# A change to a kernel

A Trainium2 kernel in raw Bass. Each change is traced through the code before it is run; then its result is given, and at the end why.

## The inputs

From the reference program:

~~~python
D_MODEL = 1024
BATCH = 1
SEQ = 512
DEPTH = 1
N_META = 16
N_HEADS = 8
HEAD_DIM = 128
ATTN_WIDTH = N_HEADS * HEAD_DIM
N_IDX_HEADS = 8
IDX_DIM = 64
TOPK_MAX = 256
CONV_WIDTH = D_MODEL
CONV_K = 3
D_FF = ((8 * D_MODEL // 3 + 255) // 256) * 256
Q_BLOCK = 128
EPS = 1e-6
IDX_SCALE = (N_IDX_HEADS ** -0.5) * (IDX_DIM ** -0.5)
_PROJ_SIZES = [ATTN_WIDTH, ATTN_WIDTH, ATTN_WIDTH,
               N_IDX_HEADS * IDX_DIM, IDX_DIM, N_IDX_HEADS,
               CONV_WIDTH, CONV_WIDTH, CONV_WIDTH,
               D_MODEL, D_MODEL]
PROJ_WIDTH = int(sum(_PROJ_SIZES))
PROJ_SPLITS = [int(s) for s in np.cumsum(_PROJ_SIZES)[:-1]]
CHUNK = 64
MIX = D_MODEL
W_LRU = MIX // 2
LRU_BLOCKS = 8
LRU_BW = W_LRU // LRU_BLOCKS
LRU_C = 8.0
CONV_A = 4
SB_HEADS = 4
SB_DH = MIX // 4 // SB_HEADS
SB_W = SB_HEADS * SB_DH
DF_HEADS = 4
DF_DV = MIX // 4 // DF_HEADS
DF_DQK = DF_DV // 2
DF_W = DF_HEADS * DF_DV
D_FF_2 = ((8 * D_MODEL // 3 + 255) // 256) * 256
CONV_FF = 3
def setup_inputs(seed=0):
    out = dict(first_inputs(seed))
    for name, value in second_inputs(seed + 1).items():
        if name != "x":
            out[name + "_2"] = value
    return out
def setup_inputs(seed=0):
    import zlib
    import numpy as np
    out = dict(_drawn_inputs(seed))
    spreads = {}
    factors = {'norm_ffn_g': 3.501,
     'norm1_g_2': 3.212,
     'conv_a_b_2': 8.476,
     'b_rgate_2': 35.903,
     'b_igate_2': 33.338,
     'lam_k1_2': 8.0,
     'subln_g_2': 28.665,
     'norm2_g_2': 11.413,
     'conv_ff_b_2': 23.593,
     'final_g_2': 22.953}
    for name, (base, spread) in spreads.items():
        noise = np.random.default_rng([zlib.crc32(name.encode()), seed]).standard_normal(out[name].shape)
        drawn = base * np.exp(spread * noise) if base else spread * noise
        out[name] = __import__('jax').numpy.asarray(drawn.astype(out[name].dtype))
    for name, factor in factors.items():
        out[name] = (out[name] * factor).astype(out[name].dtype)
    return out
~~~

## The kernel

This version passes the check below. Parts that the changes do not touch are left out, as marked.

~~~python
from contextlib import ExitStack
import numpy as np
import concourse.bass as bass
from concourse import mybir
F32 = mybir.dt.float32
F32R = mybir.dt.float32r
I32 = mybir.dt.int32
ALU = mybir.AluOpType
ACT = mybir.ActivationFunctionType
AX = mybir.AxisListType
P = 128
D = 1024
KC = D // P
T = 512
META = 16
N = T + META
WIDE = 576
HALF = N // 2
CONV_AT = META - 4
CONV_HALF = (N - CONV_AT) // 2
# ... lines 21 to 26 stand in the diff
KEPT_BUSY = 18
ROUNDS = (TOPK + PADS) // 8
IDX_SCALE = (IDX_HEADS ** -0.5) * (IDX_DIM ** -0.5)
ATT_SCALE = P ** -0.5
EPS = 1e-6
FF = 2816
FFC = FF // P
GROUPS = [(0, 8), (8, 8), (16, 6)]
DF_SCALE = 32 ** -0.5
SB_SCALE = 64 ** -0.5
LAM_INIT = 0.8 - 0.6 * float(np.exp(-0.3 * 0))
SLOPES = [2.0 ** (-8.0 * (h + 1) / 4) for h in range(4)]
GELU_C = float(np.sqrt(2.0 / np.pi))
GELU_ROOT = float(np.sqrt(0.044715))
HIDDEN = -1e30
TAKEN = -3e38
SENTINEL = 3e38
C_Q, C_K, C_V, C_QI, C_KI, C_CU, C_CB, C_CC, C_GA, C_GB = 0, 1024, 2048, 3072, 3584, 3656, 4680, 5704, 6728, 7752
STAGES = [("ki", 1, "act"), ("qi", 4, "act"), ("q", 8, "act"), ("k", 8, "act"), ("v", 8, "act"),
          ("cu", 8, "act"), ("cc", 8, "dve"), ("gates", 24, "both"), ("co", 8, "dve"), ("ao", 8, "dve"), ("wo", 8, "dve"),
# ... lines 47 to 50 left out
FIRST, COUNT, OWNER, LETGO = {}, {}, {}, {}
CREDIT = 2
_p, _n = 0, {"act": CREDIT, "dve": CREDIT}
for _name, _count, _owner in STAGES:
    FIRST[_name], COUNT[_name], OWNER[_name] = _p, _count, _owner
    LETGO[_name] = dict(_n)
    if _owner == "both":
# ... lines 58 to 73 left out
EXT = [META + P * (b + 1) for b in range(QB)]
# ... lines 75 to 80 left out
def two_blocks(nc, x, meta_tokens, norm_mix_g, w_in, w_attn_out, conv_w, w_conv_out, w_out, norm_ffn_g, w_gate,
# ... lines 82 to 84 left out
    with ExitStack() as ctx:
# ... lines 86 to 88 left out
        def region(nbytes):
            at = top[0]
# ... lines 91 to 107 left out
        ident = solo("ident", [P, P])
# ... lines 109 to 113 left out
        VEC = solo("VEC", [P, 3, P])
# ... lines 115 to 120 left out
        NMX = solo("NMX", [P, 2])
        RS = solo("RS", [P, 2])
        RINV = solo("RINV", [P, 4])
# ... lines 124 to 130 left out
        KT = place(r_b, "KT", [P, HEADS, N])
        V = place(r_b, "V", [P, 5, D])
# ... lines 133 to 137 left out
        AH = place(rb3, "AH", [P, KC, T], F32R)
        AL = place(rb3, "AL", [P, KC, T], F32R)
# ... lines 140 to 148 left out
        QT = place(r_q, "QT", [P, HEADS, T])
# ... lines 150 to 180 left out
        S = place(r_s, "S", [P, QB, PADS + N])
# ... lines 182 to 197 left out
        LT = place(rt3, "LT", [P, 2, N])
        CT = place(rt3, "CT", [P, 2, T])
        PT = place(rt3, "PT", [P, 2, 5 * P])
        QS = place(rt3, "QS", [P, 2, P])
        YS = place(rt3, "YS", [P, 2, P])
# ... lines 203 to 227 left out
        XH = place(r_operand, "XH", [P, KC, WIDE], F32R)
        XL = place(r_operand, "XL", [P, KC, WIDE], F32R)
# ... lines 230 to 234 left out
        PS = ctx.enter_context(nc.psum_tensor("PS", [P, 8, BANK], F32))
        PJ = PS[:, 0:4, :].rearrange("p (s h) n -> p s h n", s=2)
        PX, PB = PS[:, 4:6, :], PS[:, 6:8, :]
        PB6, PB7 = PS[:, 6, :], PS[:, 7, :]
# ... lines 239 to 241 left out
        TURNED_Y, TAIL_P = PJ[:, 0, 1, :], PJ[:, 1, 1, :]
# ... lines 243 to 252 left out
        PX_flat = PX[:, :, :].rearrange("p a n -> p (a n)")
# ... lines 254 to 260 left out
        freed = {"act": sem("freed_act"), "dve": sem("freed_dve")}
# ... lines 262 to 283 left out
        a_hi, a_lo = sem("a_hi"), sem("a_lo")
# ... lines 285 to 292 left out
        qs_ready, qk_done, logits_ready, max_ready = sem("qs_ready"), sem("qk_done"), sem("logits_ready"), sem("max_ready")
        exp_done, rinv_ready, p_turned, pt_ready = sem("exp_done"), sem("rinv_ready"), sem("p_turned"), sem("pt_ready")
        pv_done, ys_ready, y_turned, y_ready = sem("pv_done"), sem("ys_ready"), sem("y_turned"), sem("y_ready")
# ... lines 296 to 333 left out
        def halves(kc=KC):
            return range(kc // 2), range(kc // 2, kc)
        def conv_cols(c):
            return U[:, bass.ds(c, 1), CONV_AT:N].rearrange("p o (a n) -> p (o a) n", a=2)
        A_USE, B_USE = {}, {}
# ... lines 339 to 347 left out
        def _(sp):
# ... lines 349 to 363 left out
            def rows(at, tile, src, n):
# ... lines 365 to 485 left out
        def _(pe):
            mm = nc.tensor.matmul
# ... lines 488 to 491 left out
            def panel(name, i, at, rhs, ready, wide=0, rows=P, kc=KC, ks=None, owner=None, fresh=False):
                s, w_at = slot_of(name, i), weights_of(name, i)
                rh, rl = rhs
                ks = range(kc) if ks is None else ks
                if ks[0] == 0:
                    pe.wait_ge(w_ready, at + (FIRST[name] + 1))
                    who = owner or OWNER[name]
                    if owner is None:
                        back = 3 if name in FOUR_DEEP and not fresh else 1
                        pe.wait_ge(freed[who], at + (LETGO[name][who] - back))
                parts = [(WH, rh), (WL, rh), (WH, rl)]
                last = None
                for k in ks:
                    for n, (w, a) in enumerate(parts):
                        if ready is not None and n == 0 and k == kc - 1:
                            pe.wait_ge(a_hi if ready[0] is a_lo else b_hi, ready[1] + k + 1)
                        elif ready is not None and (n == 0 or n == 2 and k == kc - 1):
                            pe.wait_ge(ready[0], ready[1] + k + 1)
                        st, sp_ = k == 0 and n == 0, k == kc - 1 and n == 2
                        if wide:
                            for h in range(2):
                                into = PX if name == "ki" else PJ[:, s]
                                last = mm(into[0:rows, h, 0:wide], w[:, w_at, k, 0:rows], a[:, k, h * wide:(h + 1) * wide], start=st, stop=sp_)
                        else:
                            last = mm(bank_of(name, i)[0:rows], w[:, w_at, k, 0:rows], a[:, k, :], start=st, stop=sp_)
                if ks[-1] == kc - 1:
                    last.then_inc(panel_done, 1)
# ... lines 519 to 526 left out
            def entered(name):
                if OWNER[ORDER[ORDER.index(name) - 1]] != OWNER[name]:
                    pe.wait_ge(freed[last_owner(name)], LETGO[name][last_owner(name)])
            def stage(name, rhs, ready, late=0, sums=None, then=None, together=False, head=None, kc=KC, **kw):
                enter(name)
                first = 0
                prev = ORDER[ORDER.index(name) - 1]
                fresh = name in FOUR_DEEP and prev not in FOUR_DEEP and OWNER[prev] == OWNER[name]
                if together:
                    for k in range(kc):
                        for p in range(2):
                            panel(name, p, p, rhs, ready, kc=kc, ks=[k], owner="here")
                    panel(name, 2, 2, rhs, ready, kc=kc, ks=halves(kc)[0])
                    sums()
                    panel(name, 2, 2, rhs, ready, kc=kc, ks=halves(kc)[1])
                    panel(name, 3, 3, rhs, ready, kc=kc)
                    first = SLOTS
                if head:
                    for p in range(SLOTS):
                        panel(name, p, p, rhs, ready, kc=kc, **kw)
                        if p == 0:
                            head()
                    first = SLOTS
                if late:
                    early, rest = range(kc - late), range(kc - late, kc)
                    for p in range(2):
                        panel(name, p, p, rhs, ready, kc=kc, ks=early, fresh=fresh, **kw)
                    if sums:
                        sums()
                    for p in range(2):
                        panel(name, p, p, rhs, ready, kc=kc, ks=rest, **kw)
                    if then:
                        then()
                    for p in range(2, SLOTS):
                        panel(name, p, p, rhs, ready, kc=kc, **kw)
                    first = SLOTS
                turns = (COUNT[name] - first) // SLOTS
                if turns == 1:
                    for j in range(SLOTS):
                        if first == 0 and j == 1:
                            entered(name)
                        panel(name, first + j, first + j, rhs, ready, kc=kc, fresh=fresh and first == 0 and j < 2, **kw)
                elif turns:
                    assert not fresh or first
                    with pe.Fori(0, turns) as i:
                        for j in range(SLOTS):
                            if first == 0 and j == 1:
                                entered(name)
                            panel(name, j, i * SLOTS + (first + j), rhs, ready, kc=kc, **kw)
# ... lines 576 to 579 left out
            a_x = (XH[:, :, META:N], XL[:, :, META:N])
            a_conv = (XH[:, :, CONV_AT:N], XL[:, :, CONV_AT:N])
            a_t = (AH[:, :, :], AL[:, :, :])
            b_t = (BH[:, :, :], BL[:, :, :])
            mix = (a_lo, A_USE["mix"])
# ... lines 585 to 589 left out
            for k in range(KC):
                if k == 2:
                    pe.wait_ge(gain_loaded, 16)
                    nc.tensor.transpose(EARLY[:, P:P + KC], VR[V_MIX:V_MIX + KC, 0, :], ident[0:KC, 0:KC]).then_inc(gain_turned, 1)
# ... lines 594 to 597 left out
                if k == KC - 1:
# ... lines 599 to 601 left out
                    mm(RSTD_MIX, ones[:], DG[:, 0:T], start=True, stop=True).then_inc(mix_turned, 1)
                    mm(RSTD_META, ones[0:META, :], DG[0:META, T:N], start=True, stop=True).then_inc(mix_turned, 1)
# ... lines 604 to 636 left out
            pe.wait_ge(freed["act"], LETGO["qi"]["act"])
            for b in range(QB):
                last = nc.tensor.transpose(PB6[:, b * 8:b * 8 + 8], WIT[64:72, META + b * P:META + (b + 1) * P], ident[64:72, 64:72])
            last.then_inc(wq_done, 1)
            def index_product(n):
# ... lines 642 to 647 left out
                last = mm(dst[:, 0:min(EXT[b], BANK)], lhs, KI[r:r + 64, 0:min(EXT[b], BANK)], start=True, stop=True)
                if EXT[b] > BANK:
                    last = mm(dst[:, BANK:EXT[b]], lhs, KI[r:r + 64, BANK:EXT[b]], start=True, stop=True)
# ... lines 651 to 654 left out
            for h in range(2 * COUNT["q"]):
                panel("q", h // 2, h // 2, a_x, mix, ks=halves()[h % 2])
                if h == 0:
                    pe.wait_ge(freed["act"], LETGO["q"]["act"])
# ... lines 659 to 661 left out
                    index_product(n)
            stage("k", a_wide, mix, wide=HALF)
            pe.wait_ge(relu_done, QB * IDX_HEADS)
            def v_panel(par, c):
                panel("v", par, c, a_wide, mix, wide=HALF)
            def v_turn(par, c):
                pe.wait_ge(freed["act"], c + (LETGO["v"]["act"] + 1))
                pe.wait_ge(v_ready, c + 1)
                for t in range(4):
                    nc.tensor.transpose(PX[:, 0, t * P:(t + 1) * P], VTT[:, par, t * P:(t + 1) * P], ident[:])
                nc.tensor.transpose(PX[0:META, 1, 0:P], VTT[:, par, T:N], ident[:]).then_inc(v_turned, 1)
            for c in range(HEADS):
                v_panel(c, c)
                if c >= 1:
                    v_turn((c - 1) % 2, c - 1)
            stage("cu", a_conv, mix, wide=CONV_HALF, head=lambda: v_turn(1, HEADS - 1))
# ... lines 678 to 736 stand in the diff
            for g, (c0, n) in enumerate(GROUPS):
                stage(f"gu{g}", b_t, (b_lo, B_USE["ffn"]), late=g == 0, sums=lambda: late_sum("ffn"))
                stage(f"dn{g}", a_t, (a_lo, A_USE[f"act{g}"]), late=1, kc=n)
            n1 = (b_lo, B_USE["n1"])
            def between_sums():
                pe.wait_ge(ss_added["n1"], KC + 2)
                mm(PX[:, 0, 0:T], ones[:], SS[:], start=True, stop=True)
                mm(PX[:, 1, 0:T], ones[:], SSB[:], start=True, stop=True).then_inc(ss_summed["n1"], 1)
            stage("xa", b_t, n1, late=1, then=between_sums)
            pe.wait_ge(small_loaded, 16 * (6 + 4))
            pe.wait_ge(rt_ready["n1"], 2)
            for c in range(COUNT["dqk"]):
                panel("dqk", c, c, b_t, n1)
                pe.wait_ge(xc_ready, c + 1)
                if c >= 1:
                    pe.wait_ge(rg_tanh, 2 * c)
                for g in range(2):
                    mm(RGATE[g], WR[:, g, c, :], XC[:, c, :], start=True, stop=True).then_inc(rg_done, 1)
            def turn_values(j):
                pe.wait_ge(freed["dve"], LETGO[("dv", "sv")[j // 2]]["dve"] + j % 2 + 1)
                if j >= 2:
                    pe.wait_ge(df_o, 2 * DF_PAIRS - 4 + 2 * (j - 2))
                for t in range(QB):
                    last = nc.tensor.transpose(V_TURN[j][:, t * P:(t + 1) * P], VT2[:, j % 2, t * P:(t + 1) * P], ident[:])
                last.then_inc(v2_turned, 1)
            def sb_logits(c):
                pe.wait_ge(freed["dve"], LETGO["sqk"]["dve"] + 4)
                if c == 0:
                    pe.wait_ge(df_o, len(DF_UNITS))
                    pe.wait_ge(v2_ready, 4)
                    pe.wait_ge(a_lo, M2["df1"])
                else:
                    pe.wait_ge(a_lo, M2["sb1"])
                for i in SB_SEGS:
                    for h in range(2):
                        r = 64 * h
                        last = mm(SB_SET[h][:, SBO[i]:SBO[i] + SBW[i]], SQK[r:r + 64, 2 + c, i * P:(i + 1) * P], SQK[r:r + 64, c, i * P:T],
# ... lines 774 to 792 left out
            def df_scores(d):
                n, b = DF_UNITS[2 * d]
                if d == 0:
                    pe.wait_ge(freed["dve"], LETGO["dv"]["dve"])
# ... lines 797 to 923 left out
        def _(act):
# ... lines 925 to 940 left out
            for h in range(2):
                act.wait_ge(x_loaded[h], 16)
                for t in range(2):
                    go(SQX[:, h, t], XR[:, t, h * T:(h + 1) * T], ACT.Square, accum_out=small[:, 64 + 5 * h + t:65 + 5 * h + t]).then_inc(sq_act, 1)
                if h == 0:
                    act.wait_ge(gain_turned, 1)
                    go(VEC[:, 0, V_MIX:V_MIX + KC], EARLY[:, P:P + KC], ACT.Copy).then_inc(gain_ready, 1)
                    residual_rows(0)
            act.wait_ge(sq_total, 1)
            go(small[:, 79:84], small[:, 74:79], ACT.Sqrt, bias=eps_t[:], scale=1.0 / D).then_inc(root_ready, 1)
            residual_rows(1)
            act.wait_ge(rstd_mix, 1)
            for t in range(2, QB):
                go(DG[:, t * P:(t + 1) * P], ident[:], ACT.Copy, scale=small[:, 84 + t:85 + t]).then_inc(dg_act, 1)
# ... lines 955 to 958 left out
            go(XH[:, :, 0:META], META_NORMED, ACT.Copy).then_inc(meta_hi, 1)
# ... lines 960 to 968 left out
            def after(name, at):
                act.wait_ge(panel_done, at + (FIRST[name] + 1))
            after("ki", 0)
            go(cols(KI[0:64, :], N), PX[0:64, :, 0:HALF], ACT.Copy).then_inc(ki_ready, 1)
            go(cols(WIT[64:72, :], N), PX[64:72, :, 0:HALF], ACT.Copy).then_inc(freed["act"], 1)
            act.wait_ge(ki_ready, 1)
            act.dma_start(KI[64:128, :], KI[0:64, :]).then_inc(ki_twin, 16)
            def copies(name, dst, wide=False):
                with act.Fori(0, COUNT[name] // 2) as i:
                    for j in range(2):
                        s = slot_of(name, j)
                        after(name, i * 2 + j)
                        if wide:
                            go(cols(dst(i * 2 + j), N), PJ[:, s, :, 0:HALF], ACT.Copy).then_inc(freed["act"], 1)
                        else:
                            go(dst(i * 2 + j), PJ[:, s, 0, :], ACT.Copy).then_inc(freed["act"], 1)
# ... lines 985 to 987 left out
            for t in (1, 2):
                last = go(VEC[:, t, 0:4 * FFC], PB7[:, t * P:t * P + 4 * FFC], ACT.Copy)
            last.then_inc(vec_ready, 1)
            per_half = QB * IDX_HEADS // (2 * COUNT["q"])
            for h in range(2 * COUNT["q"]):
                for n in range(h * per_half, (h + 1) * per_half):
                    E = EXT[n // IDX_HEADS]
# ... lines 995 to 998 left out
                if h % 2 == 1:
                    after("q", h // 2)
                    go(QT[:, h // 2], PJ[:, slot_of("q", h // 2), 0, :], ACT.Copy).then_inc(freed["act"], 1)
            copies("k", lambda c: pick(KT, c), wide=True)
            def v_copy(par, c):
                after("v", c)
                go(cols(VTT[:, par, :], N), PJ[:, slot_of("v", par), :, 0:HALF], ACT.Copy).then_inc(freed["act"], 1)
            def v_values(c):
                act.wait_ge(v_turned, c + 1)
                at = bass.ds(c * P, P)
                go(V[:, 0:4, at], PX[:, 0, :].rearrange("p (t d) -> p t d", t=4), ACT.Copy)
                go(V[0:META, 4, at], PX[0:META, 1, 0:P], ACT.Copy).then_inc(v_ready, 1)
            act.wait_ge(v_padded, 1)
            v_copy(0, 0)
            with act.Fori(0, HEADS // 2 - 1) as i:
                v_copy(1, i * 2 + 1)
                v_values(i * 2)
                v_copy(0, i * 2 + 2)
                v_values(i * 2 + 1)
            v_copy(1, HEADS - 1)
            v_values(HEADS - 2)
            v_values(HEADS - 1)
            act.wait_ge(cl_ready, 1)
            go(small[:, 4:8], small[:, 0:4], ACT.Exp, scale=-1.0).then_inc(cl_exp, 1)
            act.wait_ge(lam_sum, 1)
            go(small[:, 42:44], small[:, 40:42], ACT.Exp).then_inc(lam_e, 1)
            with act.Fori(0, COUNT["cu"] // 2) as i:
# ... lines 1026 to 1080 stand in the diff
            for g, w in enumerate((w_rgate, w_igate)):
                for r in range(2):
                    act.dma_start(WR[64 * r:64 * r + 64, g, :, 64 * r:64 * r + 64],
                                  w[0].rearrange("(c r) i o -> r i c o", r=2)[r]).then_inc(small_loaded, 16)
            with act.Fori(0, 4) as i:
                for j in range(2):
                    act.wait_ge(mixed_ready, i * 2 + (j + 1))
                    go(pick(AH, i * 2 + j), pick(GB, i * 2 + j), ACT.Copy).then_inc(a_hi, 1)
            def feed(norm_name, stage_name, gain, dst, hi, per=1):
                with act.Fori(0, KC // 2) as i:
                    for j in range(2):
                        c = i * 2 + j
                        if per == 1:
                            act.wait_ge(freed["dve"], c + (LETGO[stage_name]["dve"] + 1))
                        elif j == 0:
                            act.wait_ge(freed["dve"], i + (LETGO[stage_name]["dve"] + 1))
                        if dst is not None:
                            act.sem_inc(act_seen, 1)
                            go(pick(dst, c), pick(H, c), ACT.Identity, bias=zero_t[:], scale=VEC[:, 0, bass.ds(c + gain, 1)]).then_inc(hi, 1)
# ... lines 1100 to 1102 left out
            def root(name):
                act.wait_ge(ss_summed[name], 1)
                go(ROOT[:], PX[:, 0, 0:T], ACT.Sqrt, bias=eps_t[:], scale=1.0 / D).then_inc(rt_ready[name], 1)
            feed("ffn", "wo", V_FFN, BH, b_hi)
            root("ffn")
            for g, (c0, n) in enumerate(GROUPS):
                name = f"gu{g}"
                with act.Fori(0, n // 2) as i:
                    for j in range(2):
                        q = i * 2 + j
                        act.wait_ge(gate_scaled, q + (c0 + 1))
                        go(SG[:, j], T1[:, j], ACT.Tanh, scale=0.5).then_inc(tanh_ready, 1)
                        act.wait_ge(ff_step, q + (c0 + 1))
                        act.sem_inc(act_seen, 1)
                        go(pick(AH, q), T2[:, j], ACT.Copy).then_inc(a_hi, 1)
            with act.Fori(0, KC // 2) as i:
                for j in range(2):
                    c = i * 2 + j
                    act.wait_ge(freed["dve"], c + (LETGO["dn2"]["dve"] + 1))
                    act.sem_inc(act_seen, 1)
                    go(pick(BH, c), pick(H, c), ACT.Identity, bias=zero_t[:], scale=GF1[:, bass.ds(c, 1)]).then_inc(b_hi, 1)
# ... lines 1124 to 1126 left out
                    go(SQB[:, j], pick(H, c), ACT.Square, scale=VEC[:, 0, bass.ds(c + V_FIN, 1)]).then_inc(sq_ready["n1"], 1)
            act.wait_ge(fin_ms, 1)
            go(ROOT[:], R[:], ACT.Sqrt, bias=eps2_t[:], scale=1.0 / D).then_inc(rt_ready["n1"], 1)
            go(RF[:], PX[:, 0, 0:T], ACT.Sqrt, bias=eps_t[:], scale=1.0 / D).then_inc(rt_ready["n1"], 1)
            def values(j):
                act.wait_ge(v2_turned, j + 1)
                c0 = (256, 256 + P, 0, P)[j]
                go(V2[:, :, c0:c0 + P], V_TURN[j].rearrange("p (t d) -> p t d", t=QB), ACT.Copy).then_inc(v2_ready, 1)
            def df_exp_of(u):
                E = (DF_UNITS[u][1] + 1) * P
                act.wait_ge(df_max, u + 1)
                for m in range(2):
                    at = 2 * (u % 4) + m
                    l = L[u // 2 % 2][:, u % 2, m, 0:E]
                    go(l, l, ACT.Exp, bias=small[:, 48 + at:49 + at], accum_out=small[:, 56 + at:57 + at]).then_inc(df_exp, 1)
            def df_turned_copy(u):
                E = (DF_UNITS[u][1] + 1) * P
                act.wait_ge(df_turned, u + 1)
                go(PT2[:, u % 2, 0:E], DF_T[u % 2][:, 0:E], ACT.Copy).then_inc(df_pt, 1)
            def df_result(u):
# ... lines 1147 to 1149 left out
                go(OSQ[:, u % 2], DF_T[u % 2][:, 0:64], ACT.Square, scale=r1, accum_out=small[:, 64 + 4 * b + n:65 + 4 * b + n]).then_inc(oc_sq, 1)
                go(OC[:, b, n * 64:(n + 1) * 64], DF_T[u % 2][:, 0:64], ACT.Identity, bias=zero_t[:], scale=r1).then_inc(df_o, 1)
            for c in range(4):
                act.wait_ge(freed["dve"], LETGO["xa"]["dve"] + c + 1)
                go(XC[:, c], XA[:, c, 3:T + 3], ACT.Identity, bias=VEC[:, 0, V_CAB + c:V_CAB + c + 1],
                   scale=VEC[:, 0, V_CAW + 12 + c:V_CAW + 13 + c]).then_inc(xc_base, 1)
            def decays(c):
                act.wait_ge(rg_done, 2 * c + 1)
                go(RP[:, c], RGATE[0], ACT.Tanh, bias=small[:, 24 + c:25 + c], scale=0.5).then_inc(rg_tanh, 1)
                act.wait_ge(rg_done, 2 * c + 2)
                go(IP[:, c], RGATE[1], ACT.Tanh, bias=small[:, 28 + c:29 + c], scale=0.5).then_inc(rg_tanh, 1)
                act.wait_ge(rg_tanh, 2 * c + 2)
                go(TH[:, c], RP[:, c], ACT.Tanh, bias=small[:, 20 + c:21 + c], scale=small[:, 20 + c:21 + c]).then_inc(lru_a, 1)
                act.wait_ge(lru_a, 3 * c + 1)
                go(RP[:, c], RP[:, c], ACT.Exp, bias=small[:, 16 + c:17 + c], scale=small[:, 16 + c:17 + c]).then_inc(lru_a, 1)
# ... lines 1165 to 1241 left out
            for g, (c0, n) in enumerate(GROUPS):
                name = f"gv{g}"
                with act.Fori(0, n // 2) as i:
                    for j in range(2):
                        q = i * 2 + j
                        for m in range(2):
                            act.wait_ge(freed["dve"], i * 4 + (LETGO[name]["dve"] + 2 * j + m + 1))
                            act.sem_inc(act_seen, 1)
                            go(T1[:, 2 * j + m], SCALED[2 * j + m], ACT.Identity,
                               bias=VEC[:, 2, bass.ds(q + (2 * FFC + FFC * m + c0), 1)],
                               scale=VEC[:, 2, bass.ds(q + (FFC * m + c0), 1)]).then_inc(conv_base, 1)
# ... lines 1253 to 1267 left out
        def _(dve):
            ts, tt, stt = nc.vector.tensor_scalar, nc.vector.tensor_tensor, nc.vector.scalar_tensor_tensor
# ... lines 1270 to 1284 left out
            for h in range(2):
                dve.wait_ge(x_loaded[h], 16)
                for t in range(2, QB):
                    x_t = XR[:, t, h * T:(h + 1) * T]
                    stt(out=SQX[:, h, t], in0=x_t, scalar=1.0, in1=x_t, op0=ALU.mult, op1=ALU.mult,
                        accum_out=small[:, 64 + 5 * h + t:65 + 5 * h + t]).then_inc(sq_dve, 1)
# ... lines 1291 to 1340 left out
            for b in range(QB):
                own = S[:, b, PADS + EXT[b] - P:PADS + EXT[b]]
                tt(own, own, hide[:], ALU.add).then_inc(topk_step, 1)
                nc.vector.memset(S[:, b, 0:PADS], SENTINEL).then_inc(topk_step, 1)
            for b in range(QB):
                base = 2 * QB + b * 2 * ROUNDS
                row = S[:, b, 0:PADS + EXT[b]]
                with dve.Fori(0, ROUNDS) as i:
                    dve.wait_ge(topk_step, i * 2 + base)
                    dve.sem_inc(dve_seen, 1)
                    nc.vector.max(MX8[:], row).then_inc(topk_step, 1)
                    dve.wait_ge(topk_step, i * 2 + (base + 1))
# ... lines 1353 to 1355 left out
            for b in range(QB):
                m = S[:, b, PADS:PADS + EXT[b]]
                ts(m, m, TAKEN / 1.5, HIDDEN, ALU.is_gt, ALU.mult).then_inc(mask_ready, 1)
# ... lines 1359 to 1370 left out
            nc.vector.tensor_reduce(small[:, 40:42], LAMV[:, 0:4:2, :], AX.X, ALU.add).then_inc(lam_sum, 1)
# ... lines 1372 to 1387 left out
            step(ts(small[:, 12:16], lam, -1.0, 0.0, ALU.mult, ALU.max))
            settled()
            step(stt(out=q, in0=q, scalar=2.0, in1=small[:, 12:16], op0=ALU.mult, op1=ALU.add))
            settled()
            step(ts(small[:, 16:20], q, -4.0, None, ALU.mult))
            step(ts(small[:, 20:24], q, 4.0, None, ALU.mult))
            step(ts(small[:, 24:28], VEC[:, 0, V_BR:V_BR + 4], 0.5, None, ALU.mult))
            step(ts(small[:, 28:32], VEC[:, 0, V_BI:V_BI + 4], 0.5, None, ALU.mult))
            step(ts(GSUB[:], GSUB[:], 1.0 - LAM_INIT, None, ALU.mult))
# ... lines 1397 to 1399 left out
            step(ts(small[:, 44:45], small[:, 44:45], LAM_INIT, None, ALU.subtract))
            settled()
            nc.vector.memset(PT[:, :, QB * P:(QB + 1) * P], 0.0).then_inc(p_padded, 1)
            dve.wait_ge(freed["act"], LETGO["cc"]["act"])
            def conv(i, j, first=False):
                c = i * 2 + j
                def tap(t):
                    return VEC[:, 0, bass.ds(c + (V_CW + t * KC), 1)]
                def seen(t):
                    return U[:, bass.ds(c, 1), META - 2 + t:N - 2 + t].rearrange("p o n -> p (o n)")
                if not first:
                    dve.wait_ge(freed["dve"], i * 2 + (LETGO["gates"]["dve"] - 1 + j))
                ts(CT[:, j], seen(2), tap(2), None, ALU.mult).then_inc(conv_step, 1)
                for t in (1, 0):
                    dve.wait_ge(conv_step, i * 6 + (3 * j + 2 - t))
                    stt(out=CT[:, j], in0=seen(t), scalar=tap(t), in1=CT[:, j], op0=ALU.mult, op1=ALU.add).then_inc(conv_step, 1)
            def multiplied(c, j):
                after("cc", c)
                u = conv_cols(c)
                tt(u, u, PJ[:, slot_of("cc", j), :, 0:CONV_HALF], ALU.mult).then_inc(freed["dve"], 1)
            with dve.Fori(0, 3) as i:
                for j in range(2):
                    multiplied(i * 2 + j, j)
            dve.wait_ge(freed["dve"], LETGO["cc"]["dve"] + 1)
            conv(0, 0, first=True)
            for j in range(2):
# ... lines 1426 to 1464 stand in the diff
            for k in range(KC):
                dve.wait_ge(b_hi, B_USE["y"] + k + 1)
                tt(BL[:, k], QT[:, k], BH[:, k].bitcast(F32), ALU.subtract).then_inc(b_lo, 1)
            dve.wait_ge(b_lo, B_USE["y"] + KC)
            nc.vector.memset(WR[:], 0.0).then_inc(wr_cleared, 1)
            step(nc.vector.memset(XA[:, :, 0:3], 0.0))
            with dve.Fori(0, 2) as i:
                for j in range(4):
                    after("co", i * 4 + j)
                    g = pick(GB, i * 4 + j)
                    stt(out=g, in0=g, scalar=1.0, in1=bank_of("co", j), op0=ALU.add, op1=ALU.mult).then_inc(freed["dve"], 1)
            with dve.Fori(0, 2) as i:
                for j in range(4):
                    c = i * 4 + j
                    after("ao", c)
                    ga, gb = pick(GA, c), pick(GB, c)
                    stt(out=ga, in0=ga, scalar=1.0, in1=bank_of("ao", j), op0=ALU.add, op1=ALU.mult).then_inc(freed["dve"], 1)
                    dve.wait_ge(freed["dve"], c + (LETGO["ao"]["dve"] + 1))
                    tt(gb, ga, gb, ALU.add).then_inc(mixed_ready, 1)
                    dve.wait_ge(a_hi, c + (A_USE["mixed"] + 1))
                    tt(pick(AL, c), gb,
                       pick(AH, c).bitcast(F32), ALU.subtract).then_inc(a_lo, 1)
# ... lines 1487 to 1489 left out
            def feed(norm_name, c, j, gain, hi_dst, lo_dst, hi, lo, use):
                dve.wait_ge(hi, c + (use + 1))
                stt(out=pick(lo_dst, c), in0=pick(H, c), scalar=VEC[:, 0, bass.ds(c + gain, 1)], in1=pick(hi_dst, c).bitcast(F32),
# ... lines 1493 to 1495 left out
                tt(SS[:], SS[:], SQT[:, j], ALU.add).then_inc(ss_added[norm_name], 1)
            def residual(name, scale, to=None):
                if to:
                    begin(to[0])
                with dve.Fori(0, COUNT[name] // 4) as i:
                    for j in range(4):
                        after(name, i * 4 + j)
                        h = pick(H, i * 4 + j)
                        stt(out=h, in0=bank_of(name, j), scalar=scale, in1=h, op0=ALU.mult, op1=ALU.add).then_inc(freed["dve"], 1)
                        if to:
                            feed(to[0], i * 4 + j, j % 2, *to[1:])
            def late_scale(name):
                dve.wait_ge(rt_ready[name], 1)
                nc.vector.reciprocal(R[:], ROOT[:]).then_inc(rstd_ready[name], 1)
# ... lines 1510 to 1513 left out
            for g, (c0, n) in enumerate(GROUPS):
                name = f"gu{g}"
                with dve.Fori(0, n // 2) as i:
                    for j in range(2):
                        q = i * 2 + j
                        after(name, i * 4 + 2 * j)
                        dve.wait_ge(a_lo, q + (A_USE[f"act{g}"] - 1))
                        tt(T1[:, j], bank_of(name, 2 * j), R[:], ALU.mult).then_inc(freed["dve"], 1)
                        dve.wait_ge(freed["dve"], i * 4 + (LETGO[name]["dve"] + 2 * j + 1))
# ... lines 1523 to 1526 left out
                        stt(out=T1[:, j], in0=SG[:, j], scalar=1.0, in1=T1[:, j], op0=ALU.add, op1=ALU.mult).then_inc(silu_ready, 1)
                        dve.wait_ge(silu_ready, q + (c0 + 1))
                        dve.wait_ge(freed["dve"], i * 4 + (LETGO[name]["dve"] + 2 * j + 2))
                        tt(T2[:, j], T1[:, j], T2[:, j], ALU.mult).then_inc(ff_step, 1)
                        dve.wait_ge(a_hi, q + (A_USE[f"act{g}"] + 1))
                        tt(pick(AL, q), T2[:, j], pick(AH, q).bitcast(F32), ALU.subtract).then_inc(a_lo, 1)
                if g < 2:
                    residual(f"dn{g}", 0.5)
            dve.wait_ge(a_lo, A_USE["act2"] + GROUPS[2][1])
# ... lines 1536 to 1538 left out
            nc.vector.memset(PB6, 0.0).then_inc(ss_added["n1"], 1)
            for c in range(KC):
                after("dn2", c)
                h = H[:, c]
                stt(out=h, in0=bank_of("dn2", c), scalar=0.5, in1=h, op0=ALU.mult, op1=ALU.add).then_inc(freed["dve"], 1)
# ... lines 1544 to 1567 left out
            def df_logits(u):
                n, b = DF_UNITS[u]
                E = (b + 1) * P
                at, h = 48 + 2 * (u % 4), u % 2
# ... lines 1572 to 1577 left out
            def df_combine(v):
                E = (DF_UNITS[v][1] + 1) * P
                at = 2 * (v % 4)
# ... lines 1581 to 1810 left out
~~~

## The check

Each version is built for the chip and then run in the instruction-level simulator with its race detector on. The run must end, and the outputs must be finite and agree with the reference within bounds. A version can fail by a data race, a semaphore race, a deadlock, NaN or inf, wrong values, a read of memory that it has not written, or a refusal by the build. The simulator fills memory that was never written with NaN and refuses most reads of bytes that still belong to an earlier tile.

## Change 1, to the kernel above

~~~diff
--- before.py
+++ after.py
@@ -21,6 +21,8 @@
 BANK = 512
 QB = T // P
 HEADS = 8
+PAIRS = QB
+FEW_AT = 64
 IDX_HEADS, IDX_DIM = 8, 64
 TOPK = min(256, N // 4)
 PADS = -TOPK % 8
@@ -678,59 +680,69 @@
             stage("cc", a_conv, mix, wide=CONV_HALF)
             enter("gates")
             pe.wait_ge(v_ready, HEADS + 1)
-            units = [(j, b) for j in range(2) for b in range(QB)]
-            NU = len(units)
-            def qk(i, r, u):
-                j, b = units[u]
-                pe.wait_ge(qs_ready, i * (2 * NU) + (r * NU + u + 1))
-                pe.wait_ge(logits_ready, i * (2 * NU) + (r * NU + u + 1))
-                head = KT[:, bass.ds(i * 4 + (2 * r + j), 1), :].rearrange("p o n -> p (o n)")
-                last = mm(PX[:, 0, 0:min(EXT[b], BANK)], QS[:, u % 2], head[:, 0:min(EXT[b], BANK)], start=True, stop=True)
-                if EXT[b] > BANK:
-                    last = mm(PX[:, 1, 0:EXT[b] - BANK], QS[:, u % 2], head[:, BANK:EXT[b]], start=True, stop=True)
-                last.then_inc(qk_done, 1)
-            def turn_p(i, r, u):
-                j, b = units[u]
-                pe.wait_ge(exp_done, i * (2 * NU) + (r * NU + u + 1))
-                pe.wait_ge(pt_ready, i * (2 * NU) + (r * NU + u + 1))
-                for t in range(b + 1):
-                    nc.tensor.transpose(PB6[:, t * P:(t + 1) * P], LT[:, u % 2, t * P:(t + 1) * P], ident[:])
-                nc.tensor.transpose(TAIL_P[0:META, 0:P], LT[:, u % 2, (b + 1) * P:EXT[b]], ident[:]).then_inc(p_turned, 1)
-            def pv(i, r, u):
-                j, b = units[u]
-                at = bass.ds(i * (4 * P) + (2 * r + j) * P, P)
-                pe.wait_ge(pt_ready, i * (2 * NU) + (r * NU + u + 2))
-                pe.wait_ge(ys_ready, i * (2 * NU) + (r * NU + u + 1))
-                for t in range(b + 1):
-                    mm(PB7[:, 0:P], PT[:, u % 2, t * P:(t + 1) * P], V[:, t, at], start=t == 0, stop=False)
-                mm(PB7[:, 0:P], PT[:, u % 2, 4 * P:5 * P], V[:, b + 1, at],
-                   start=False, stop=True).then_inc(pv_done, 1)
-            def turn_y(i, r, u):
-                pe.wait_ge(ys_ready, i * (2 * NU) + (r * NU + u + 2))
-                pe.wait_ge(y_ready, i * (2 * NU) + (r * NU + u + 1))
-                nc.tensor.transpose(TURNED_Y[:, 0:P], YS[:, u % 2], ident[:]).then_inc(y_turned, 1)
+            def blocks(p):
+                return (0, QB - 1) if p % 2 == 0 else (1, 2)
+            def qk(i, r, p):
+                n = r * PAIRS + p
+                pe.wait_ge(qs_ready, i * (2 * PAIRS) + (n + 1))
+                pe.wait_ge(logits_ready, i * (4 * PAIRS) + (2 * n + 1))
+                head = KT[:, bass.ds(i * 4 + (2 * r + p // 2), 1), :].rearrange("p o n -> p (o n)")
+                small_e, large_e = (EXT[b] for b in blocks(p))
+                if large_e > BANK:
+                    mm(PX[:, 1, 0:large_e - BANK], QS[:, 1], head[:, BANK:large_e], start=True, stop=True)
+                mm(PX[:, 1, FEW_AT:FEW_AT + small_e], QS[:, 0], head[:, 0:small_e], start=True, stop=True).then_inc(qk_done, 1)
+                mm(PX[:, 0, 0:min(large_e, BANK)], QS[:, 1], head[:, 0:min(large_e, BANK)], start=True, stop=True).then_inc(qk_done, 1)
+            def turn_p(i, r, p):
+                n = r * PAIRS + p
+                pe.wait_ge(exp_done, i * (4 * PAIRS) + (2 * n + 2))
+                pe.wait_ge(pt_ready, i * (4 * PAIRS) + (2 * n + 1))
+                few, many = blocks(p)
+                for t in range(few + 1):
+                    nc.tensor.transpose(TAIL_P[:, t * P:(t + 1) * P], LT[:, 0, t * P:(t + 1) * P], ident[:])
+                for k, b in enumerate((few, many)):
+                    last = nc.tensor.transpose(TAIL_P[0:META, (2 + k) * P:(3 + k) * P], LT[:, k, (b + 1) * P:EXT[b]], ident[:])
+                last.then_inc(p_turned, 1)
+                for t in range(many + 1):
+                    last = nc.tensor.transpose(PB6[:, t * P:(t + 1) * P], LT[:, 1, t * P:(t + 1) * P], ident[:])
+                last.then_inc(p_turned, 1)
+            def pv(i, r, p):
+                n = r * PAIRS + p
+                at = bass.ds(i * (4 * P) + (2 * r + p // 2) * P, P)
+                pe.wait_ge(pt_ready, i * (4 * PAIRS) + (2 * n + 3))
+                pe.wait_ge(ys_ready, i * (2 * PAIRS) + (n + 1))
+                for k, b in enumerate(blocks(p)):
+                    for t in range(b + 1):
+                        mm(PB7[:, k * P:(k + 1) * P], PT[:, k, t * P:(t + 1) * P], V[:, t, at], start=t == 0, stop=False)
+                    last = mm(PB7[:, k * P:(k + 1) * P], PT[:, k, 4 * P:5 * P], V[:, b + 1, at], start=False, stop=True)
+                last.then_inc(pv_done, 1)
+            def turn_y(i, r, p):
+                n = r * PAIRS + p
+                pe.wait_ge(ys_ready, i * (2 * PAIRS) + (n + 2))
+                pe.wait_ge(y_ready, i * (2 * PAIRS) + (n + 1))
+                for k in range(2):
+                    last = nc.tensor.transpose(TURNED_Y[:, k * P:(k + 1) * P], YS[:, k], ident[:])
+                last.then_inc(y_turned, 1)
             with pe.Fori(0, 2) as i:
                 for r in range(2):
-                    for half in range(12):
-                        j = half // 2
-                        if half == 1:
+                    qk(i, r, 0)
+                    for j in range(6):
+                        who = "dve" if j % 3 == 2 else "act"
+                        base = LETGO["gates"]
+                        if who == "dve":
+                            pe.wait_ge(freed["dve"], i * 4 + (base["dve"] + 2 * r + j // 3 + 1))
+                        else:
+                            pe.wait_ge(freed["act"], i * 8 + (base["act"] + 4 * r + (0, 0, None, 1, 2)[j] - (1 if j == 0 else 0)))
+                        panel("gates", 6 * r + j, i * 12 + (6 * r + j), a_x, mix, owner="here")
+                        if j == 0:
                             entered("gates")
-                        if half % 2 == 0:
-                            who = "dve" if j % 3 == 2 else "act"
-                            base = LETGO["gates"]
-                            if who == "dve":
-                                pe.wait_ge(freed["dve"], i * 4 + (base["dve"] + 2 * r + j // 3 + 1))
-                            else:
-                                pe.wait_ge(freed["act"], i * 8 + (base["act"] + 4 * r + (0, 0, None, 1, 2)[j] - (1 if j == 0 else 0)))
-                        panel("gates", 6 * r + j, i * 12 + (6 * r + j), a_x, mix, ks=halves()[half % 2], owner="here")
-                        if half - 3 >= 0 and half - 3 < NU:
-                            turn_y(i, r, half - 3)
-                        if half - 2 >= 0 and half - 2 < NU:
-                            pv(i, r, half - 2)
-                        if half - 1 >= 0 and half - 1 < NU:
-                            turn_p(i, r, half - 1)
-                        if half < NU:
-                            qk(i, r, half)
+                        if 0 <= j - 2 < PAIRS:
+                            turn_y(i, r, j - 2)
+                        if 0 <= j - 1 < PAIRS:
+                            pv(i, r, j - 1)
+                        if j < PAIRS:
+                            turn_p(i, r, j)
+                        if j + 1 < PAIRS:
+                            qk(i, r, j + 1)
             stage("co", a_t, (a_lo, A_USE["conv"]))
             stage("ao", b_t, (b_lo, B_USE["y"]))
             stage("wo", a_t, (a_lo, A_USE["mixed"]), late=1)
@@ -1026,55 +1038,55 @@
                 for j in range(2):
                     after("cu", i * 2 + j)
                     go(conv_cols(i * 2 + j), PJ[:, slot_of("cu", j), :, 0:CONV_HALF], ACT.Copy).then_inc(freed["act"], 1)
-            units = [(j, b) for j in range(2) for b in range(QB)]
-            NU = len(units)
+            def both(head, p):
+                rows = QT[:, bass.ds(head, 1), :].rearrange("p o (b n) -> p (o b) n", n=P)
+                return rows[:, 0:QB:QB - 1] if p % 2 == 0 else rows[:, 1:3]
             act.wait_ge(h_stored, 16)
             act.wait_ge(p_padded, 1)
+            def stage_q(i, p):
+                if i is None:
+                    i = 0
+                else:
+                    act.wait_ge(qk_done, i * (2 * PAIRS) + 2 * p)
+                go(QS[:], both(i * 2 + p // 2, p), ACT.Copy, scale=ATT_SCALE).then_inc(qs_ready, 1)
+            stage_q(None, 0)
             def gate_turns(i, last=False):
-                def stage_q(u):
-                    j, b = units[u]
-                    g = i * NU + u
-                    if u >= 2:
-                        act.wait_ge(qk_done, i * NU + (u - 1))
-                    go(QS[:, u % 2], QT[:, bass.ds(i * 2 + j, 1), b * P:(b + 1) * P].rearrange("p o n -> p (o n)"),
-                       ACT.Copy, scale=ATT_SCALE).then_inc(qs_ready, 1)
-                stage_q(0)
-                stage_q(1)
-                for s in range(NU + 4):
-                    j = s // 2
-                    if s % 2 == 1 and j < 6 and j % 3 != 0:
+                for g in range(PAIRS + 3):
+                    j = g - 1
+                    if 0 <= j < 6 and j % 3 != 0:
                         act.wait_ge(panel_done, i * 6 + (FIRST["gates"] + j + 1))
                         go(pick(GA if j % 3 == 1 else GB, i * 2 + j // 3), PJ[:, slot_of("gates", j), 0, :],
                            ACT.Tanh, scale=0.5).then_inc(freed["act"], 1)
-                    if 0 <= s - 3 < NU:
-                        u = s - 3
-                        act.wait_ge(y_turned, i * NU + (u + 1))
+                    if 0 <= g - 3 < PAIRS:
+                        p = g - 3
+                        act.wait_ge(y_turned, i * PAIRS + (p + 1))
                         act.sem_inc(act_seen, 1)
-                        go(QT[:, bass.ds(i * 2 + units[u][0], 1), units[u][1] * P:(units[u][1] + 1) * P].rearrange("p o n -> p (o n)"),
-                           TURNED_Y[:, 0:P], ACT.Copy).then_inc(y_ready, 1)
-                    if 0 <= s - 1 < NU:
-                        u = s - 1
-                        b = units[u][1]
-                        act.wait_ge(p_turned, i * NU + (u + 1))
-                        go(PT[:, u % 2, 0:(b + 1) * P], PB6[:, 0:(b + 1) * P], ACT.Copy)
-                        go(PT[0:META, u % 2, 4 * P:5 * P], TAIL_P[0:META, 0:P], ACT.Copy).then_inc(pt_ready, 1)
-                    if s < NU:
-                        b = units[s][1]
-                        act.wait_ge(max_ready, i * NU + (s + 1))
-                        go(LT[:, s % 2, 0:EXT[b]], LT[:, s % 2, 0:EXT[b]], ACT.Exp, bias=NMX[:, s % 2:s % 2 + 1],
-                           accum_out=RS[:, s % 2:s % 2 + 1]).then_inc(exp_done, 1)
-                    if s + 2 < NU:
-                        stage_q(s + 2)
-                    if last and s in (NU, NU + 1):
+                        go(both(i * 2 + p // 2, p), TURNED_Y[:, 0:2 * P].rearrange("p (k n) -> p k n", k=2), ACT.Copy).then_inc(y_ready, 1)
+                    if 0 <= g - 1 < PAIRS:
+                        p = g - 1
+                        few, many = (0, QB - 1) if p % 2 == 0 else (1, 2)
+                        act.wait_ge(p_turned, i * (2 * PAIRS) + (2 * p + 1))
+                        go(PT[:, 0, 0:(few + 1) * P], TAIL_P[:, 0:(few + 1) * P], ACT.Copy)
+                        go(PT[0:META, :, 4 * P:5 * P], TAIL_P[0:META, 2 * P:4 * P].rearrange("p (k n) -> p k n", k=2), ACT.Copy).then_inc(pt_ready, 1)
+                        act.wait_ge(p_turned, i * (2 * PAIRS) + (2 * p + 2))
+                        go(PT[:, 1, 0:(many + 1) * P], PB6[:, 0:(many + 1) * P], ACT.Copy).then_inc(pt_ready, 1)
+                    if g < PAIRS:
+                        for k, b in enumerate((0, QB - 1) if g % 2 == 0 else (1, 2)):
+                            act.wait_ge(max_ready, i * (2 * PAIRS) + (2 * g + k + 1))
+                            go(LT[:, k, 0:EXT[b]], LT[:, k, 0:EXT[b]], ACT.Exp, bias=NMX[:, k:k + 1],
+                               accum_out=RS[:, k:k + 1]).then_inc(exp_done, 1)
+                        if not (last and g == PAIRS - 1):
+                            stage_q(i, g + 1)
+                    if last and g in (PAIRS, PAIRS + 1):
                         act.wait_ge(qk_done, HEADS * QB)
                         act.wait_ge(freed["dve"], LETGO["co"]["dve"])
-                        for k in halves()[s - NU]:
+                        for k in halves()[g - PAIRS]:
                             go(AH[:, k], U[:, k, META:N], ACT.Copy).then_inc(a_hi, 1)
             with act.Fori(0, 3) as i:
                 gate_turns(i)
             gate_turns(3, last=True)
             act.wait_ge(panel_done, FIRST["co"])
-            act.wait_ge(y_ready, 1 + HEADS * QB)
+            act.wait_ge(y_ready, 1 + HEADS * QB // 2)
             for k in range(KC):
                 go(BH[:, k], QT[:, k], ACT.Copy).then_inc(b_hi, 1)
             act.wait_ge(wr_cleared, 1)
@@ -1426,39 +1438,39 @@
                 multiplied(6 + j, j)
             dve.wait_ge(mask_ready, 2 * QB)
             dve.wait_ge(freed["dve"], LETGO["gates"]["dve"])
-            units = [(j, b) for j in range(2) for b in range(QB)]
-            NU = len(units)
             def gate_turns(i, last=False):
-                for s in range(NU + 2):
-                    if s in (1, 7):
-                        j = s // 6
+                for g in range(PAIRS + 2):
+                    if g in (1, 4):
+                        j = g // 3
                         after("gates", i * 6 + 3 * j)
                         dve.wait_ge(conv_step, i * 6 + 3 * (j + 1))
                         tt(U[:, bass.ds(i * 2 + j, 1), META:N].rearrange("p o n -> p (o n)"), CT[:, j],
                            PJ[:, slot_of("gates", 3 * j), 0, :], ALU.mult).then_inc(freed["dve"], 1)
-                    if 0 <= s - 1 < NU:
-                        u = s - 1
-                        dve.wait_ge(exp_done, i * NU + (u + 1))
-                        nc.vector.reciprocal(RINV[:, u % 4:u % 4 + 1], RS[:, u % 2:u % 2 + 1]).then_inc(rinv_ready, 1)
-                    if 0 <= s - 2 < NU:
-                        u = s - 2
-                        dve.wait_ge(rinv_ready, i * NU + (u + 1))
-                        dve.wait_ge(pv_done, i * NU + (u + 1))
-                        ts(YS[:, u % 2], PB7[:, 0:P], RINV[:, u % 4:u % 4 + 1], None, ALU.mult).then_inc(ys_ready, 1)
-                    if s < NU:
-                        b = units[s][1]
-                        dve.wait_ge(qk_done, i * NU + (s + 1))
-                        tt(LT[:, s % 2, 0:EXT[b]], PX_flat[:, 0:EXT[b]], S[:, b, PADS:PADS + EXT[b]], ALU.add).then_inc(logits_ready, 1)
-                        dve.wait_ge(logits_ready, i * NU + (s + 2))
-                        nc.vector.tensor_reduce(NMX[:, s % 2:s % 2 + 1], LT[:, s % 2, 0:EXT[b]], AX.X, ALU.max, negate=True).then_inc(max_ready, 1)
-                    if s == 5:
+                    if 0 <= g - 1 < PAIRS:
+                        p = g - 1
+                        dve.wait_ge(exp_done, i * (2 * PAIRS) + (2 * p + 2))
+                        nc.vector.reciprocal(RINV[:, 2 * (p % 2):2 * (p % 2) + 2], RS[:]).then_inc(rinv_ready, 1)
+                    if 0 <= g - 2 < PAIRS:
+                        p = g - 2
+                        dve.wait_ge(rinv_ready, i * PAIRS + (p + 1))
+                        dve.wait_ge(pv_done, i * PAIRS + (p + 1))
+                        tt(YS[:], PB7[:, 0:2 * P].rearrange("p (k n) -> p k n", k=2),
+                           RINV[:, 2 * (p % 2):2 * (p % 2) + 2].unsqueeze(2).to_broadcast([P, 2, P]), ALU.mult).then_inc(ys_ready, 1)
+                    if g < PAIRS:
+                        for k, b in enumerate((0, QB - 1) if g % 2 == 0 else (1, 2)):
+                            at = BANK + FEW_AT if k == 0 else 0
+                            dve.wait_ge(qk_done, i * (2 * PAIRS) + (2 * g + k + 1))
+                            tt(LT[:, k, 0:EXT[b]], PX_flat[:, at:at + EXT[b]], S[:, b, PADS:PADS + EXT[b]], ALU.add).then_inc(logits_ready, 1)
+                            dve.wait_ge(logits_ready, i * (2 * PAIRS) + (2 * g + k + 2))
+                            nc.vector.tensor_reduce(NMX[:, k:k + 1], LT[:, k, 0:EXT[b]], AX.X, ALU.max, negate=True).then_inc(max_ready, 1)
+                    if g == 2:
                         conv(i, 1)
-                if not last:
-                    conv(i + 1, 0)
+                    if g == PAIRS and not last:
+                        conv(i + 1, 0)
             with dve.Fori(0, 3) as i:
                 gate_turns(i)
             gate_turns(3, last=True)
-            dve.wait_ge(pv_done, HEADS * QB)
+            dve.wait_ge(pv_done, HEADS * QB // 2)
             for k in range(KC):
                 dve.wait_ge(a_hi, A_USE["conv"] + k + 1)
                 tt(AL[:, k], U[:, k, META:N], AH[:, k].bitcast(F32), ALU.subtract).then_inc(a_lo, 1)
~~~

### Trace

1. Hunks in order.
 - Constants: `PAIRS = 4`, `FEW_AT = 64`.
 - PE gates section: units of one block become pairs (0,3) and (1,2). It touches PX (banks 4, 5), PB6 (6), PB7 (7), TAIL_P (bank 3), TURNED_Y (bank 1), both halves of QS, LT, PT and YS, and most of the attention semaphores. Panels are no longer split in halves, and `qk` runs one pair ahead.
 - ACT: `both`, `stage_q`, new loop over g, final `y_ready` count.
 - DVE: new loop, RINV pairs, a broadcast `tt` into YS, conv moved to g == 2 and g == 4, final `pv_done` count.

2. Initial counts. The old DVE waited `logits_ready` at s+2 after s+1 adds, and the old pv waited `pt_ready` at u+2, so logits_ready, pt_ready, ys_ready and y_ready each start at 1. The old `1 + HEADS * QB` for y_ready agrees.

3. New counts. Per pair: qs_ready 1, qk_done 2, logits_ready 2, max_ready 2, exp_done 2, p_turned 2, pt_ready 2, rinv_ready 1, pv_done 1, ys_ready 1, y_turned 1, y_ready 1. PE's i covers 8 pairs: `i * (4 * PAIRS)` = 16 for the doubled ones, `i * (2 * PAIRS)` = 8 for the single ones. ACT and DVE's i covers 4 pairs: 8 and 4. First pair: qk waits qs 1, logits 1. Pair n=5 (i=0, r=1, p=1): logits 11 = 1 + 10, all five earlier pairs. Last, n=7, i=1: pt for pv 16+17 = 33 = 1 + 32. Totals: qk_done 32 = `HEADS * QB`, pv_done 16, y_ready 17. All constants agree.

4. qk and PX. EXT is 144, 272, 400, 528. Even pair: tail of block 3 to bank 5 columns 0:16, block 0 to 64:208, inc 1; then bank 4 columns 0:512, inc 2. Odd pair: block 1 to 64:336, block 2 to bank 4 0:400. Does the second `start=True` in bank 5 hurt the first? It clears bits, not data, as the Trainium skill's PSUM page says, and neither result accumulates further. DVE's first add reads 576 onward of PX_flat, bank 5, while PE may still write only bank 4: no collision. The next qk waits for both adds.

5. QS. `QT` as [P,4,128] sliced 0:4:3 gives blocks 0 and 3, and 1:3 gives 1 and 2; QS[:,0] is the small block, QS[:,1] the large, as qk uses them. `stage_q(i, g+1)` waits qk_done 8i + 2(g+1), so pair g's matmuls are done. `stage_q(i, 4)` reads head 2i+2; the last turn skips it. QT is overwritten by y only at g = p+3, after its staging and product.

6. Does LT, now reused every pair, get overwritten under turn_p(g-1)? DVE's add of pair g waits qk_done of pair g, and PE issues turn_p(j) before qk(j+1). The TensorE page gives matmuls completing in program order, so the transposes have finished. Across r, turn_p(3) precedes the next qk(0).

7. PT: ACT writes both halves of pair p after p_turned of p; PE issues pv(j-1) before turn_p(j), so the reads are finished. YS: DVE writes pair p after pv_done; turn_y(p-1) stands before pv(p) in the same trip. PB7 is rewritten after ys of the pair before; group k=0 ends before k=1's start clears the bank's bits. PB6 and TAIL_P wait pt_ready 2n+1, meaning all earlier copies are done.

8. TAIL_P layout: small block in 0:256, tails at 256:384 and 384:512 on 16 partitions, exactly one bank. ACT reads bank 3 after the first increment while PE writes bank 6. The tail copy [16,2,128] lands in PT[0:16, :, 512:640]; rows above remain zero from the `p_padded` memset. Bank 3 and bank 1 are freed from cc before use: `entered("gates")` still precedes turn_p(0). The helper `enter` and `slot_of` are left out; the gates panels were already read from PJ[:, s, 0], banks 0 and 2.

9. RS and NMX are reused every pair. NMX: recip(g-1) waits exp_done for both exps of pair g-1 before the reduces of pair g, so closed. RS: exp(g) overwrites what recip(g-1) reads. Exp(g) waits max_ready of pair g; that reduce follows recip(g-1), then an add, then a wait on the add's logits_ready. Formerly a rinv_ready wait stood between; now the one executed covers only g-2. The VectorE queue is strict FIFO and, by the Trainium skill's VectorE page, the next op does not start until the pipe empties, so the add's completion carries recip's. ACT's pairs of `PT` copies with one increment already use the same form of order. This is the thinnest ordering here. RINV alternates in two pairs: recip(g-1) and ys(g-2) use different halves, and ys(g-3) is a step earlier on the same engine, with logits waits in between.

10. Deadlock. PE order in one r: qk0, panel0, tp0, qk1, panel1, pv0, tp1, qk2, panel2, ty0, pv1, tp2, qk3, panel3, ty1, pv2, tp3, panel4, ty2, pv3, panel5, ty3.
 - ACT: exp0, q1; pt0, exp1, q2; panel1, pt1, exp2, q3; panel2, y0, pt2, exp3, q4; y1, pt3; panel4, y2; panel5, y3.
 - DVE: add0; panel0, recip0, add1; recip1, ys0, add2, conv; recip2, ys1, add3; panel3, recip3, ys2, conv; ys3.
 - Panel2 needs DVE's panel0 evacuation at g=1, before anything PE holds back. Panel3 needs ACT's panel1 at g=2; panel4 needs panel2 at g=3; panel5 needs DVE's panel3 at g=4. turn_y0 needs ys0, which needs exp1 and pv0, both earlier. pv3 needs pt3, after y1, which needs ty1. No cycle. The next r's qk0 needs q4, already staged. h_stored is awaited before the first staging as before; its producer is left out.

11. conv. Order remains (i,0), (i,1), (i+1,0), so conv_step counts hold. conv(i+1,0) at g=4 waits freed of LETGO+2i+1, met by panel 0 at g=1, which consumed CT[:,0]. CT[:,1] from g=2 is consumed at g=4.

12. Tail. AH copies at g=4, 5 wait qk_done 32 and LETGO["co"], met by DVE g=4, which needs nothing after ACT's g=4 wait. AL still waits for all 16 pv_done. Removed halves: panel with `ks=None` does both wait and increment.

13. Legality: `tt` takes one PSUM input and one SBUF input of step 0, both fp32, writing [P,2,128] to SBUF; one PSUM input is allowed. `both` gives a strided 3-D pattern; only free dims are stepped. The `unsqueeze`/`to_broadcast` calls on an AP do not appear in the printed lines, a small build risk.

14. Weighing: no fault found. The riskiest access is exp(g) writing RS over recip(g-1), closed by the in-order DVE chain behind `max_ready`; next is LT reuse, closed by turn_p preceding qk on PE. The forecast is that the version passes; the residual risks are a stricter race detector on RS and the broadcast operand.

Verdict before the run: it passes the check (chance of passing: 82 in 100).

### Result

The version failed with a data race.

~~~text
PsumBankConflict: PSUM bank conflict (core 0): PE WRITE(PS) and the earlier Activation READ(PS) both use PSUM bank 1, partitions 0-31, and nothing orders them: the earlier instruction is Activation instruction #258 and engine PE is only synchronized with Activation instructions through #257.
Prior Instruction I-9895 : ACT Activation out=[dt.float32@QT_84_set+3712:[[4096, 128], [1, 256]]] in=[dt.float32@PS_set+512:[[4096, 128], [1, 256]], 0, 1, 0] func=ActivationFunctionType.Copy  update:S[y_ready]++1
Current Instruction I-4669 :  PE Matmult wait:S[a_lo]>=9 out=[dt.float32@PS_set+512:[[4096, 128], [1, 512]]] in=[dt.float32r@AH_77_set:[[4096, 128], [1, 512]], dt.float32r@WH_50_set+2048:[[4096, 128], [1, 128]]] start_tensor_calc=True stop_tensor_calc=False tile_size=(128, 128) tile_position=(0, 0) 
~~~

## Trying a fix

The message names a PE matmul that waits on `a_lo` and writes bank 1, and Activation #258, which reads the 256 columns of `TURNED_Y` and increments `y_ready`. PE is synchronized only through #257. In ACT's last `gate_turns`, g == 6 evacuates panel j == 5, incrementing `freed["act"]`, and only then copies y of p = 3. PE's likely last handshake before `stage("co", ...)` is that increment. The old loop copied the last y at s == 10, before panel 5 at s == 11, so the increment covered it. The new order, set off by `if 0 <= g - 3 < PAIRS:` after `j = g - 1`, puts it one instruction late. A repair must order "co" after the final copy. Waiting for `y_ready` at 1 + 16 = 17 on PE names that dependency directly and leaves ACT's order alone.

~~~diff
--- before.py
+++ after.py
@@ -744,4 +744,5 @@
                         if j + 1 < PAIRS:
                             qk(i, r, j + 1)
+            pe.wait_ge(y_ready, 1 + HEADS * QB // 2)
             stage("co", a_t, (a_lo, A_USE["conv"]))
             stage("ao", b_t, (b_lo, B_USE["y"]))
~~~

The wait needs all 16 y copies and the initial count, the same 17 that ACT awaits before `BH`. PE has already issued every `turn_y` by then, and ACT's last copy needs nothing from "co", so no cycle arises. Bank 3's last ACT reads at g == 4 precede the panel 5 increment. The remaining risk is another ordering in left-out lines that the old tail supplied and this first failure hid. Chance of passing: 88 in 100.

The patched version passed the check.

The run confirms that the missing order was between the last y copy and stage "co", and the check met no second fault behind it; the patched version was not run on a chip. The wait cures the fault. Standing before the whole stage, it also holds back "co" panels that write other banks, so their overlap with that copy is given up. Moving the y copy ahead of the panel copy at g == 6 on ACT is another possible mend. It was not run, and it holds only if PE waits for the last `freed["act"]` increment before "co" writes bank 1.

## Why change 1 failed

The deciding rule is on the Trainium skill's PSUM page: a TensorE write and a ScalarE read of one bank and quadrant must be ordered, whichever columns they touch. On a chip an overlap raises `PSUM_COLLISION` and spoils data; if "co" writes another bank first, that may usually hide it (not run). Before the change, the order of ACT's own queue put the last `freed["act"]` increment behind the last read of bank 1.

The trace in hindsight. No step followed bank 1 out of the loop. Step 10 wrote the deciding order for ACT, "panel5, y3", but used it only to look for a cycle. Step 12 went through the tail for AH, AL and counts and never asked which banks `stage("co", ...)` writes. It was assumed that the end of the gates stage covered the attention's last reader, so the "no fault found" of step 14 is false, and the access it ranks as riskiest is not the one that failed. The printed code shows otherwise: the DVE loop takes "co" from `bank_of("co", j)` for four j, `PJ` is banks 0 to 3, `TURNED_Y` is bank 1, and in the failing version PE has no printed `y_ready` wait after the last `turn_y`.

Step 9 also leaned on the VectorE pipe drain to say that a later completion carries the reciprocal's. The Trainium skill's VectorE page calls the drain a start-to-start gap, not a visibility fence, so it does not show that the reciprocal's write has landed. The order of `RS` needs less: only that the reciprocal has read `RS` before exp(g) writes it. The in-order VectorE queue takes that read before the add's, and `max_ready` comes after the wait on the add's `logits_ready`, so the conclusion of step 9 on `RS` stands. The patched version keeps those lines and the check accepted them. Steps 3, 10 and 11 recount correctly.

To carry over. When a loop's schedule is regrouped, list the last access to each PSUM bank by each engine in the loop and check that the next stage's first access to that bank by another engine is ordered after it, directly or through a chain of waits. A wait on an increment of the same engine covers it only if that increment comes with that access or later.
